# A change to a kernel

A Trainium2 kernel in raw Bass. Each change is traced through the code before it is run; then its result is given, and at the end why.

## The inputs

From the reference program:

~~~python
D_MODEL = 1024
BATCH = 1
SEQ = 1024
DEPTH = 2
GRID_W = 64
CTX_LEN = 256
EPS = 1e-6
F_GROUPS = 4
F_GDIM = 64
F_WIDTH = F_GROUPS * F_GDIM
NA_HEADS = 8
HEAD_DIM = 64
NA_WIDTH = NA_HEADS * HEAD_DIM
NA_WIN_R = 8
NA_WIN_C = 16
ATTN_SCALE = HEAD_DIM ** -0.5
ROPE_BASE = 10000.0
ROPE_HALF = HEAD_DIM // 2
ROPE_PER_AXIS = HEAD_DIM // 4
CONV_WIDTH = 256
CONV_K = 3
N_BRANCH = 3
COL_F = 0
COL_Q = COL_F + F_WIDTH
COL_K = COL_Q + NA_WIDTH
COL_V = COL_K + NA_WIDTH
COL_CX = COL_V + NA_WIDTH
COL_CB = COL_CX + CONV_WIDTH
COL_CC = COL_CB + CONV_WIDTH
COL_G = COL_CC + CONV_WIDTH
IN_WIDTH = COL_G + N_BRANCH * D_MODEL
N_EXPERTS = 16
N_GROUPS = 4
EXPERTS_PER_GROUP = N_EXPERTS // N_GROUPS
TOPK_GROUPS = 1
TOP_K = 2
D_EXPERT = 512
MOE_BLOCK = 128
kernel_name = 'hybrid_fourier_na_conv_grouped_moe_dit'
_drawn_inputs = setup_inputs
def setup_inputs(seed: int = 0) -> dict:
    key = jax.random.key(seed)
    ks = jax.random.split(key, 24)
    D = D_MODEL
    def nrm(k, shape, scale):
        return jax.random.normal(k, shape, jnp.float32) * scale
    return {
        'x': nrm(ks[0], (BATCH, SEQ, D), 1.0),
        'c': nrm(ks[1], (BATCH, D), 1.0),
        'ctx': nrm(ks[2], (BATCH, CTX_LEN, D), 1.0),
        'c_ctx': nrm(ks[3], (D,), 1.0),
        'ada_w': nrm(ks[4], (DEPTH, D, 6 * D), 0.5 * D ** -0.5),
        'ada_b': nrm(ks[5], (DEPTH, 6 * D), 0.02),
        'norm1_g': 1.0 + nrm(ks[6], (DEPTH, D), 0.05),
        'w_in': nrm(ks[7], (DEPTH, D, IN_WIDTH), D ** -0.5),
        'qn_g': 1.0 + nrm(ks[8], (DEPTH, HEAD_DIM), 0.05),
        'kn_g': 1.0 + nrm(ks[9], (DEPTH, HEAD_DIM), 0.05),
        'rpb': nrm(ks[10], (DEPTH, NA_HEADS, 2 * NA_WIN_R - 1, 2 * NA_WIN_C - 1), 0.2),
        'conv_w': nrm(ks[11], (DEPTH, CONV_K, CONV_WIDTH), CONV_K ** -0.5),
        'w_f': nrm(ks[12], (DEPTH, F_WIDTH, D), F_WIDTH ** -0.5),
        'w_na': nrm(ks[13], (DEPTH, NA_WIDTH, D), NA_WIDTH ** -0.5),
        'w_cv': nrm(ks[14], (DEPTH, CONV_WIDTH, D), CONV_WIDTH ** -0.5),
        'w_o': nrm(ks[15], (DEPTH, D, D), D ** -0.5),
        'norm2_g': 1.0 + nrm(ks[16], (DEPTH, D), 0.05),
        'router_w': nrm(ks[17], (D, N_EXPERTS), D ** -0.5),
        'router_b': nrm(ks[18], (N_EXPERTS,), 0.01),
        'w1': nrm(ks[19], (DEPTH, N_EXPERTS, D, D_EXPERT), D ** -0.5),
        'w3': nrm(ks[20], (DEPTH, N_EXPERTS, D, D_EXPERT), D ** -0.5),
        'w2': nrm(ks[21], (DEPTH, N_EXPERTS, D_EXPERT, D), D_EXPERT ** -0.5),
    }
def setup_inputs(seed=0):
    import zlib
    import numpy as np
    out = dict(_drawn_inputs(seed))
    spreads = {}
    factors = {'qn_g': 5.909, 'kn_g': 5.512, 'rpb': 6.499}
    for name, (base, spread) in spreads.items():
        noise = np.random.default_rng([zlib.crc32(name.encode()), seed]).standard_normal(out[name].shape)
        drawn = base * np.exp(spread * noise) if base else spread * noise
        out[name] = __import__('jax').numpy.asarray(drawn.astype(out[name].dtype))
    for name, factor in factors.items():
        out[name] = (out[name] * factor).astype(out[name].dtype)
    return out
~~~

## The kernel

This version passes the check below. Parts that the changes do not touch are left out, as marked.

~~~python
import concourse.bass as bass
from concourse import mybir
from contextlib import ExitStack
import numpy as np
F32 = mybir.dt.float32
F32R = mybir.dt.float32r
I32 = mybir.dt.int32
ALU = mybir.AluOpType
ACT = mybir.ActivationFunctionType
AX = mybir.AxisListType
P = 128
D = 1024
DEPTH = 2
# ... lines 14 to 19 left out
NTX = SEQ // P
NT = (SEQ + CTX) // P
# ... lines 22 to 24 left out
HD = 64
NAW = HEADS * HD
PAIRS = HEADS // 2
# ... lines 28 to 33 left out
LOCAL = KEY_R * KEY_C
# ... lines 35 to 57 left out
A_X = 0
A_H = A_X + NT * D
# ... lines 60 to 70 left out
    def up(self, instruction, by=1):
# ... lines 72 to 76 left out
def hybrid_backbone(nc, a, out):
    with ExitStack() as es:
# ... lines 79 to 93 left out
        state = dict(
            nc=nc, a=a, out=out, banks=banks, wide=wide, vec=vec, mod=mod, scale1=scale1, ident=ident, eps=eps_col,
# ... lines 96 to 179 left out
class Modulations:
    CH = 12
    def __init__(self, s, first, count, weights, rows, order=None):
        self.s, self.weights, self.rows = s, weights, rows
        self.chunks = order or range(first, first + count)
# ... lines 185 to 241 left out
def arrive_and_project(s, layer, last):
    nc, sem, place, part, vec, mod, banks = (s[k] for k in ("nc", "sem", "place", "part", "vec", "mod", "banks"))
    HI, LO, U = part(A_H, NT, KD, P), part(A_X, NT, KD, P), place(A_U, NT, F_WIDTH)
    X, XN = place(A_H, NT, D), place(A_X, NT, D)
# ... lines 246 to 258 left out
    junk = place(at + 2 * D, D)
# ... lines 260 to 272 left out
    sq = s["squares"]
# ... lines 274 to 291 left out
    s_x, s_st = {t: sem(f"x_loaded_{t}") for t in range(NTX if layer else 0, NT)}, [sem(f"stored_{i}") for i in range(4)]
    s_trig, s_tab, s_mm, s_free, s_vc = sem("trig_loaded"), sem("tables"), sem("row_product"), sem("f_rows"), \
        sem("v_rows")
    s_sq, s_ss, s_rt, s_ri, s_xr = sem("q_squared"), sem("q_sums"), sem("q_root"), sem("q_rinv"), sem("q_scaled")
# ... lines 296 to 317 left out
    with nc.Block() as block:
        @block.sync
        def _(sp):
            s["clear_last"](sp)
            if layer == 0:
                def load_x(t):
                    rows = s["a"]["x"][0][t * P:(t + 1) * P] if t < NTX else \
                        s["a"]["ctx"][0][(t - NTX) * P:(t - NTX + 1) * P]
                    sp.dma_start(X[:, t], rows).then_inc(s_x[t], 16)
# ... lines 327 to 343 left out
            else:
# ... lines 345 to 347 left out
                for t in range(NT):
# ... lines 349 to 351 left out
                    if t == 3:
                        for q in range(NTX, NT):
                            sp.dma_start(X[:, q], s["x_rows"][q * P:(q + 1) * P]).then_inc(s_x[q], 16)
# ... lines 355 to 376 left out
        def _(pe):
# ... lines 378 to 461 left out
            for q in range(3):
                m = max(m for m in range(len(second)) if (4 + m) % 8 == q)
                pe.wait_ge(s_xr, m + 1)
                for k in range(KD):
# ... lines 466 to 468 left out
                    cols = slice(q * P, (q + 1) * P)
# ... lines 470 to 473 left out
        def _(act):
# ... lines 475 to 483 left out
            def measure(t):
                if layer:
                    act.wait_ge(s_up, t + 1)
                    act.dma_start(s["x_rows"][t * P:(t + 1) * P], X[:, t]).then_inc(s_xst[t % 4], 16)
                    to = XN[:, t]
                else:
                    act.wait_ge(s_x[t], 16)
                    if t:
                        act.wait_ge(s_x2, t)
                    to = junk
                act.activation(to, X[:, t], ACT.Square, accum_out=sq[:, t:t + 1]).then_inc(s_x2, 1)
                act.wait_ge(s_x2, t + 1)
                act.activation(root[:, t:t + 1], sq[:, t:t + 1], ACT.Sqrt, bias=s["eps"][:, 0:1], scale=1.0 / D)\
# ... lines 497 to 569 left out
            for m, (c, t) in enumerate(second):
# ... lines 571 to 580 left out
                act.activation(sqb[m % 2], banks[(4 + m) % 8][:], ACT.Square).then_inc(s_sq, 1)
                act.wait_ge(s_ss, m + 1)
                act.activation(hroot[:, m % 2], ssum[:, m % 2], ACT.Sqrt, bias=s["eps"][:, 0:1],
                               scale=1.0 / HD).then_inc(s_rt, 1)
        @block.vector
        def _(dve):
# ... lines 587 to 590 left out
            def update(t):
# ... lines 592 to 594 left out
                if t >= NTX:
                    dve.wait_ge(s_x[t], 16)
                dve.wait_ge(s_gy, t + 1)
                dve.tensor_tensor(X[:, t], X[:, t], XN[:, t], ALU.add).then_inc(s_up, 1)
            def scale(t):
# ... lines 600 to 604 left out
                dve.scalar_tensor_tensor(XN[:, t], X[:, t], rstd[:, t:t + 1], gain[w], ALU.mult, ALU.mult)\
                    .then_inc(s_a, 1)
            def norm(t):
                w = t // NTX
                scale(t)
# ... lines 610 to 612 left out
            def leave_turned(t):
                for h in range(2):
                    dve.wait_ge(s_hi, 2 * t + h + 1)
                    at = slice(4 * h, 4 * h + 4)
# ... lines 617 to 621 left out
            if layer == 0:
# ... lines 623 to 630 left out
                dve.memset(s["eps"][:], EPS).then_inc(s_eps, 1)
# ... lines 632 to 635 left out
                for n in range(4):
                    _, w, h = rows[n]
                    dve.wait_ge(s_b, n + 1)
                    cs = slice(h * 512, (h + 1) * 512)
                    dve.tensor_tensor(gain[w][:, cs], banks[n][:], gain1[:, cs], ALU.mult).then_inc(s_gain, 1)
                scale(0)
# ... lines 642 to 678 left out
            for m, (c, t) in enumerate(second):
# ... lines 680 to 687 left out
                dve.wait_ge(s_sq, m + 1)
                if m >= 2:
                    dve.wait_ge(s_rt, m - 1)
                dve.tensor_reduce(ssum[:, b], sqb[b].rearrange("p (h d) -> p h d", d=HD), AX.X,
# ... lines 692 to 744 left out
def conv_branch(s, layer, last):
# ... lines 746 to 769 left out
    s_x, s_g, s_u, s_y = sem("conv_x"), sem("conv_gate"), sem("conv_u"), sem("conv_y")
# ... lines 771 to 778 left out
    with nc.Block() as block:
# ... lines 780 to 795 left out
        def _(pe):
            turn = None
            for n, (j, (t0, tn, _)) in enumerate(work):
# ... lines 799 to 803 left out
                for q in range(3):
                    cols = slice(q * P, (q + 1) * P)
# ... lines 806 to 827 left out
        def _(act):
            for k in range(KD):
                act.activation(whi[1][:, k], wb[:, 1, k], ACT.Copy).then_inc(s_whi, 1)
            for n, (j, (t0, tn, _)) in enumerate(work):
# ... lines 832 to 834 left out
                act.activation(xc[n % 2][:, 0:tn], banks[3 * (n % 2)][:, 0:tn], ACT.Copy).then_inc(s_x, 1)
# ... lines 836 to 839 left out
        def _(dve):
# ... lines 841 to 849 left out
            for n, (j, (t0, tn, off)) in enumerate(work):
                for q in range(3):
                    if q == 2:
                        dve.wait_ge(s_x, n + 1)
# ... lines 854 to 983 left out
def load_queries_and_keys(s, sp, pair, last, q_loaded, k_loaded):
    qs, ks, _ = attention_inputs(s)
    cols = slice(pair * P, (pair + 1) * P)
# ... lines 987 to 993 left out
def load_bias_rows(s, sp, layer, pair, k, loaded):
    to = attention_inputs(s)[2][(pair * 6 + k) % 3]
    for h in range(2):
        c0 = h * (LOCAL + CTX)
        sp.dma_start(to[:, c0:c0 + LOCAL], s["a"]["bias"][layer, pair, k, :, h]).then_inc(loaded, 16)
def attention(s, layer, last):
# ... lines 1000 to 1011 left out
    qs, ks, bias = attention_inputs(s)
# ... lines 1013 to 1056 left out
    with nc.Block() as block:
        @block.sync
        def _(sp):
# ... lines 1060 to 1063 left out
            def load_v(pair, w):
                b, cols = pair % 2, slice(pair * P, (pair + 1) * P)
# ... lines 1066 to 1101 left out
        def _(pool):
            for i in range(3):
                pool.memset(bias[i][:, LOCAL:LOCAL + CTX], 0.0).then_inc(s_zero, 1)
# ... lines 1105 to 1204 left out
        def _(dve):
# ... lines 1206 to 1211 left out
            def add_bias(n):
# ... lines 1213 to 1218 left out
                for h in range(2):
                    if local(n):
# ... lines 1221 to 1223 left out
                        to_add = bias[load % 3][:, h * LOCAL:h * LOCAL + KEYS]
                    else:
                        to_add = bias[0][:, LOCAL:KEYS]
                    dve.tensor_tensor_reduce(out=pr[n % 2][h][:, 0:w], in0=wide[h][:, 0:w], in1=to_add, scale=1.0,
                                             scalar=-3e38, op0=ALU.add, op1=ALU.max,
                                             accum_out=x[:, h:h + 1]).then_inc(s_bi, 1)
# ... lines 1230 to 1275 left out
        def _(act):
# ... lines 1277 to 1284 left out
            def exponentials(n, h):
# ... lines 1286 to 1288 left out
                act.activation(pr[n % 2][h][:, 0:w], pr[n % 2][h][:, 0:w], ACT.Exp, bias=x[:, 2 + h:3 + h],
                               accum_out=x[:, 4 + h:5 + h]).then_inc(s_pr, 1)
# ... lines 1291 to 1296 left out
            def copy_rest(n):
                c = slice(0, 3 * P) if local(n) else slice(2 * P, 3 * P)
# ... lines 1299 to 1558 left out
def mix_and_route(s, layer, last):
    nc, sem, place, vec, mod, banks, part = (s[k] for k in ("nc", "sem", "place", "vec", "mod", "banks", "part"))
    NQ = NTX if last else NT
# ... lines 1562 to 1568 left out
    X, H2 = [place(i * D, D) for i in range(3)], [place((3 + i) * D, D) for i in range(3)]
    mul, add = place(6 * D, 2, D), place(8 * D, 2, D)
    HT2 = [place(A_H + t * D, KD, P) for t in range(NQ)]
    junk = [place(A_H + t * D, D) for t in range(NQ)]
# ... lines 1573 to 1587 left out
    S, M, OH = ([cell(*dims) for _ in range(2)] for dims in ((2, EXP), (2, EXP), (2, 2 * EXP)))
# ... lines 1589 to 1592 left out
    sq, root, rstd, sqh = cell(NT), cell(NT), cell(NT), cell(4)
    sc2 = cell(KD, 2)
    nb, acc, nbr, cmp, cols, before = cell(8), cell(EXP), cell(EXP), cell(EXP), cell(8), cell(EXP)
# ... lines 1596 to 1603 left out
    s_mm, s_t, s_x = sem("out_product"), sem("gated_out"), sem("x_updated")
    s_sq, s_rt, s_r, s_a, s_h2 = sem("squares2"), sem("root2"), sem("rstd2"), sem("rows_scaled2"), sem("h2_ready")
    s_half = sem("half_square")
# ... lines 1607 to 1618 left out
    def order(t, h):
        return 2 * h + t if t < 2 else 2 * t + h
    def updated(t):
        return order(t, 1) + 1
    with nc.Block() as block:
        @block.sync
        def _(sp):
            s["clear_last"](sp)
            def load_x(t):
# ... lines 1628 to 1631 left out
                sp.dma_start(X[t % 3], rows).then_inc(s_xl[t % 3], 16)
            load_x(0)
            for i in range(2):
                rows = slice(4 * i, 4 * i + 4)
# ... lines 1636 to 1643 left out
            for t in range(NQ):
                if t == NQ - 1:
                    if last:
                        sp.wait_ge(s_mm, 2 * NQ)
# ... lines 1648 to 1652 left out
                sp.wait_ge(s_x, updated(t))
                to = s["out"][0] if last else s["x_rows"]
                sp.dma_start(to[t * P:(t + 1) * P], X[t % 3]).then_inc(s_xst[t % 3], 16)
                sp.wait_ge(s_h2, t + 1 if t < NQ - 1 else NQ + 1)
                sp.dma_start(s["h2_rows"][t * P:(t + 1) * P], H2[t % 3]).then_inc(s_hst[t % 3], 16)
                if t + 3 < NQ:
# ... lines 1659 to 1668 left out
            for q in range(3):
                sp.wait_ge(s_xst[q], 16 * len(range(q, NQ, 3)))
                sp.wait_ge(s_hst[q], 16 * len(range(q, NQ, 3)))
        @block.tensor
        def _(pe):
# ... lines 1674 to 1682 left out
            def product(t, h):
                n = order(t, h)
# ... lines 1685 to 1694 left out
            def turn(t):
                pe.wait_ge(s_h2, t + 1)
                if t == 0:
                    pe.wait_ge(s_bc, len(broadcasts))
                else:
                    pe.wait_ge(s_tc, 2 * t)
                for h in range(2):
                    if t == NQ - 1 and h:
                        pe.wait_ge(s_h2, NQ + 1)
                    for j in range(4):
                        mm = pe.transpose(banks[4 + h][:, j * P:(j + 1) * P],
                                          H2[t % 3][:, (4 * h + j) * P:(4 * h + j + 1) * P], s["ident"][:])
                    mm.then_inc(s_tn, 1)
            def logits(t):
                if t == 0:
                    pe.wait_ge(s_ld, 64)
                elif t % 2 == 0:
                    pe.wait_ge(s_sg, t // 2)
                pe.wait_ge(s_tc, 2 * t + 2)
                at = t % 2 * EXP
                for k in range(KD):
                    mm = pe.matmul(banks[6][:, at:at + EXP], HT2[t][:, k, :], rw[:, k, :], start=k == 0,
                                   stop=k == KD - 1)
                mm.then_inc(s_lg, 1)
            def rank(p):
                if p == 0:
                    pe.wait_ge(s_one, 1)
                    pe.wait_ge(s_zero, 1)
                else:
                    pe.wait_ge(s_rk, p)
                    pe.wait_ge(s_ms, p)
                pe.wait_ge(s_m, p + 1)
                pe.matmul(banks[7][:, 0:2 * EXP], tri, M[p % 2].rearrange("p t e -> p (t e)"), start=True, stop=False)
                pe.matmul(banks[7][:, EXP:2 * EXP], ones, M[p % 2][:, 0], start=False, stop=False)
                pe.matmul(banks[7][:, 0:2 * EXP].rearrange("p (t e) -> p t e", e=EXP), ones,
                          MS[(p + 1) % 2].unsqueeze(1).broadcast_to([P, 2, EXP]), start=False, stop=True)\
                    .then_inc(s_pp, 1)
            for n in range(2 * NW):
                broadcast(n)
            product(0, 0)
            product(1, 0)
            for n in range(2 * NW, 6 * NW):
                broadcast(n)
            product(0, 1)
            product(1, 1)
            turn(0)
            for i in range(2, NQ + 3):
                if i < NQ:
                    product(i, 0)
                if i - 2 < NQ:
                    logits(i - 2)
                if i % 2 == 0 and i >= 4:
                    rank(i // 2 - 2)
                if i < NQ:
                    product(i, 1)
                if i - 1 < NQ:
                    turn(i - 1)
            pe.wait_ge(s_sg, NQ // 2)
            pe.wait_ge(s_ms, NQ // 2)
            pe.matmul(banks[6][0:EXP, 32:33], MS[(NQ // 2 - 1) % 2], ones[:, 0:1], start=True, stop=True).then_inc(s_cnt, 1)
            pe.wait_ge(s_nb, 1)
            pe.matmul(banks[4][:, 0:EXP], nb[0:EXP, 0:1].broadcast_to([EXP, P]), upto[0:EXP], start=True, stop=True)\
                .then_inc(s_up, 1)
            pe.wait_ge(s_cols, 1)
            for j in range(2):
                mm = pe.matmul(banks[5][0:1, j * P:(j + 1) * P], cols[:, j:j + 1], s["ident"][:], start=True, stop=True)
            mm.then_inc(s_row, 1)
        @block.scalar
        def _(act):
            def round_weights(h, k):
                if h and k % 4 == 0:
                    act.wait_ge(s_w[k // 4], 16)
                act.activation(whi[h][:, k], wo[h][:, k], ACT.Copy).then_inc(s_whi, 1)
            def round_merged(t):
                act.activation(MHI[:, t], MERGED[:, :, t * P:(t + 1) * P], ACT.Copy).then_inc(s_mhi, 1)
            def copy_turned(t):
                for h in range(2):
                    act.wait_ge(s_tn, 2 * t + h + 1)
                    act.activation(HT2[t][:, 4 * h:4 * h + 4].rearrange("p a b -> p (a b)"), banks[4 + h][:], ACT.Copy)\
                        .then_inc(s_tc, 1)
            def score(p):
                act.wait_ge(s_lg, 2 * p + 2)
                if p >= 2:
# ... lines 1778 to 1796 stand in the diff
                act.activation(sqh[:, 3:4], s["eps"][:, 0:1], ACT.Sigmoid)
            def norm(t):
                act.wait_ge(s_x, updated(t))
                act.activation(junk[t], X[t % 3], ACT.Square, accum_out=sq[:, t:t + 1]).then_inc(s_sq, 1)
                act.wait_ge(s_sq, t + 1)
                act.activation(root[:, t:t + 1], sq[:, t:t + 1], ACT.Sqrt, bias=s["eps"][:, 0:1], scale=1.0 / D)\
                    .then_inc(s_rt, 1)
            def copy_rows(n):
                v, w, h = broadcasts[n]
                act.wait_ge(s_b, n + 1)
                act.activation((g1, mul, add)[v][:, w, h * 512:(h + 1) * 512], banks[4 + n % 4][:], ACT.Copy)\
                    .then_inc(s_bc, 1)
            round_merged(0)
            for k in range(KD):
                round_weights(0, k)
            round_merged(1)
            for n in range(6 * NW):
                copy_rows(n)
            for k in range(KD):
                round_weights(1, k)
            round_merged(2)
            norm(0)
            for i in range(1, NQ + 2):
                if 3 <= i + 1 < NQ:
# ... lines 1821 to 1832 stand in the diff
            def do(instruction):
                step.up(instruction)
                dve.wait_ge(s_c, step.now())
            def leave_weights(h, k):
                dve.wait_ge(s_whi, h * KD + k + 1)
                dve.tensor_tensor(wlo[h][:, k], wo[h][:, k], whi[h][:, k].bitcast(F32), ALU.subtract)\
                    .then_inc(s_wlo, 1)
            def update(t, h):
                n, cs = order(t, h), slice(h * 512, (h + 1) * 512)
                dve.wait_ge(s_mm, n + 1)
                if n >= 2:
                    dve.wait_ge(s_x, n - 1)
                dve.tensor_tensor(tmp[n % 2], banks[n % 4][:], g1[:, t // NTX, cs], ALU.mult).then_inc(s_t, 1)
                if h == 0:
                    dve.wait_ge(s_xl[t % 3], 16 * (t // 3 + 1))
                dve.wait_ge(s_t, n + 1)
                dve.tensor_tensor(X[t % 3][:, cs], X[t % 3][:, cs], tmp[n % 2], ALU.add).then_inc(s_x, 1)
            def norm(t):
                w = t // NTX
                dve.wait_ge(s_rt, t + 1)
                dve.reciprocal(rstd[:, t:t + 1], root[:, t:t + 1]).then_inc(s_r, 1)
                dve.wait_ge(s_r, t + 1)
                if t >= 3:
                    dve.wait_ge(s_hst[t % 3], 16 * (t // 3))
                    dve.wait_ge(s_tn, 2 * (t - 2))
                parts = 2 if t == NQ - 1 else 1
                for h in range(parts):
                    cs = slice(h * D // parts, (h + 1) * D // parts)
                    dve.scalar_tensor_tensor(H2[t % 3][:, cs], X[t % 3][:, cs], rstd[:, t:t + 1], mul[:, w, cs],
                                             ALU.mult, ALU.mult).then_inc(s_a, 1)
                    dve.wait_ge(s_a, t + h + 1)
                    dve.tensor_tensor(H2[t % 3][:, cs], H2[t % 3][:, cs], add[:, w, cs], ALU.add).then_inc(s_h2, 1)
            def per_tile(x, n):
                return x.unsqueeze(2).broadcast_to([P, 2, n])
            def mark_groups(p):
                Sc = S[p % 2]
                dve.wait_ge(s_sg, p + 1)
                do(dve.tensor_tensor(SB, Sc, vec[:, V_RB:V_RB + EXP].unsqueeze(1).broadcast_to([P, 2, EXP]), ALU.add))
                g = SB.rearrange("p t (g e) -> p (t g) e", e=4)
                do(dve.tensor_tensor(hi, g[:, :, 0:2], g[:, :, 2:4], ALU.max))
                do(dve.tensor_tensor(both, g[:, :, 0:2], g[:, :, 2:4], ALU.add))
                do(dve.tensor_tensor(top, hi[:, :, 0], hi[:, :, 1], ALU.add))
                do(dve.tensor_tensor(mark, both[:, :, 0], both[:, :, 1], ALU.max))
                do(dve.tensor_tensor(top, top, mark, ALU.max))
                top2, mark2 = (x.rearrange("p (t g) -> p t g", g=4) for x in (top, mark))
                do(dve.tensor_reduce(one, top2, AX.X, ALU.max))
                do(dve.tensor_tensor(mark2, top2, per_tile(one, 4), ALU.is_equal))
                do(dve.tensor_tensor(mark2, mark2, desc[:, 0:4].unsqueeze(1).broadcast_to([P, 2, 4]), ALU.mult))
                do(dve.tensor_reduce(one, mark2, AX.X, ALU.max))
                do(dve.tensor_tensor(mark2, mark2, per_tile(one, 4), ALU.not_equal))
                do(dve.scalar_tensor_tensor(g, mark.unsqueeze(2).broadcast_to([P, 8, 4]), NEG, g, ALU.mult, ALU.add))
            def choose(p):
                to = OH[p % 2]
                for j in range(2):
                    chosen = to[:, j].rearrange("p (t e) -> p t e", e=EXP)
                    do(dve.tensor_reduce(one, SB, AX.X, ALU.max))
                    do(dve.tensor_tensor(T1, SB, per_tile(one, EXP), ALU.is_equal))
                    do(dve.tensor_tensor(T1, T1, desc.unsqueeze(1).broadcast_to([P, 2, EXP]), ALU.mult))
                    do(dve.tensor_reduce(one, T1, AX.X, ALU.max))
                    do(dve.tensor_tensor(chosen, T1, per_tile(one, EXP), ALU.is_equal))
                    if j == 0:
                        do(dve.scalar_tensor_tensor(SB, chosen, 2 * NEG, SB, ALU.mult, ALU.add))
                if p >= 2:
                    dve.wait_ge(s_pp, p - 1)
                dve.tensor_tensor(M[p % 2].rearrange("p t e -> p (t e)"), to[:, 0], to[:, 1], ALU.add).then_inc(s_m, 1)
            def weigh(p):
                Sc, to = S[p % 2], OH[p % 2]
                do(dve.tensor_tensor(T2, Sc.rearrange("p t e -> p (t e)").unsqueeze(1).broadcast_to([P, 2, 2 * EXP]),
                                     to, ALU.mult))
                do(dve.tensor_reduce(wd.rearrange("p j t -> p (j t)"), T2.rearrange("p j (t e) -> p (j t) e", e=EXP),
                                     AX.X, ALU.add))
                do(dve.tensor_tensor(fd[:, 0], wd[:, 0], wd[:, 1], ALU.add))
                do(dve.reciprocal(fd[:, 1], fd[:, 0]))
                dve.tensor_tensor(infof[:, 2 * p:2 * p + 2, :, 1].rearrange("p t j -> p j t"), wd,
                                  fd[:, 1].unsqueeze(1).broadcast_to([P, 2, 2]), ALU.mult).then_inc(s_wt, 1)
                dve.wait_ge(s_m, p + 1)
                if p:
                    dve.wait_ge(s_pp, p)
                    dve.wait_ge(s_ms, p)
                do(dve.tensor_tensor(MS[p % 2], MS[(p + 1) % 2], M[p % 2][:, 0], ALU.add))
                dve.tensor_tensor(MS[p % 2], MS[p % 2], M[p % 2][:, 1], ALU.add).then_inc(s_ms, 1)
            def locate(p):
# ... lines 1915 to 1920 left out
                do(dve.tensor_reduce(fd.rearrange("p j t -> p (j t)"), T2.rearrange("p j (t e) -> p (j t) e", e=EXP),
                                     AX.X, ALU.add))
# ... lines 1923 to 1944 left out
            for i in range(2, NQ + 3):
                if i < NQ:
                    update(i, 0)
                if i - 1 < NQ - 1:
# ... lines 1949 to 1951 left out
                if i < NQ:
# ... lines 1953 to 1955 left out
                if i == NQ - 1:
# ... lines 1957 to 1964 left out
            dve.tensor_reduce(nb[0:EXP, 0:1], SB[0:EXP, 0, 0:NT], AX.X, ALU.add).then_inc(s_nb, 1)
# ... lines 1966 to 1971 left out
            do(dve.tensor_reduce(cols[:, 2:3], cmp, AX.X, ALU.add))
            do(dve.tensor_scalar(T1[:, 0], acc, acc[:, EXP - 1:EXP], None, ALU.is_lt))
            do(dve.tensor_reduce(cols[:, 3:4], T1[:, 0], AX.X, ALU.add))
            do(dve.tensor_tensor(T1[:, 0], cmp, nbr, ALU.mult))
            do(dve.tensor_reduce(cols[:, 4:5], T1[:, 0], AX.X, ALU.add))
# ... lines 1977 to 1989 left out
        def _(pool):
            def leave_merged(t):
                pool.wait_ge(s_mhi, t + 1)
                at = slice(t * P, (t + 1) * P)
# ... lines 1994 to 2004 left out
            for i in range(2, NQ + 3):
                if i + 1 < NQ:
# ... lines 2007 to 2010 left out
            pool.wait_ge(s_sent, 32 * NQ)
def experts(s, layer, last):
# ... lines 2013 to 2064 left out
    with nc.Block() as block:
# ... lines 2066 to 2206 left out
        def _(act):
# ... lines 2208 to 2250 left out
            def copy_y(r, b):
                act.wait_ge(s_is[b], r * 16 + 32)
                for h in range(2):
                    act.wait_ge(s_y, r * 4 + (2 * b + h + 3))
                    act.activation(yb[b][:, h * 512:(h + 1) * 512], banks[6 + h][:], ACT.Copy, scale=weight[b])\
# ... lines 2256 to 2284 left out
        def _(dve):
            dve.sem_inc(s_split, 2 * PIECES)
            def split_weights(e, n, i):
                b, at = slot_of(n), slice(i * PK, (i + 1) * PK)
# ... lines 2289 to 2295 left out
            for half in range(2):
                at = slice(4 * half, 4 * half + 4)
# ... lines 2298 to 2314 left out
            if not last:
                raw_at, hi_at = w_rows_at()
                pieces = [(0, F_WIDTH, slice(0, KD))] + [(3, NAW, slice(k, k + 4)) for k in (0, 4)]
# ... lines 2318 to 2333 left out
        def _(pool):
            pool.sem_inc(s_g, 1)
            pool.sem_inc(s_xl, 2)
            def leave_turned(half, b, n):
                pool.wait_ge(s_xh, n * 4 + (2 * half + 6))
                at = slice(4 * half, 4 * half + 4)
# ... lines 2340 to 2464 left out
def kernel(**inputs):
# ... lines 2466 to 2498 left out
    bias = table[:, :, _bias_places()].reshape(DEPTH, PAIRS, 2, 6, P, LOCAL).transpose(0, 1, 3, 4, 2, 5)
    w13 = np.stack([arr(n).reshape(DEPTH, EXP, KD, P, DE).transpose(0, 1, 3, 2, 4) for n in ("w1", "w3")], 3)
    data = dict(
# ... lines 2502 to 2504 left out
        w_gates=np.concatenate(parts, 3), bias=bias,
# ... lines 2506 to 2520 left out
~~~

## The check

Each version is built for the chip and then run in the instruction-level simulator with its race detector on. The run must end, and the outputs must be finite and agree with the reference within bounds. A version can fail by a data race, a semaphore race, a deadlock, NaN or inf, wrong values, a read of memory that it has not written, or a refusal by the build. The simulator fills memory that was never written with NaN and refuses most reads of bytes that still belong to an earlier tile.

## Change 1, to the kernel above

~~~diff
--- before.py
+++ after.py
@@ -1778,19 +1778,20 @@
                     act.wait_ge(s_wt, p - 1)
                 act.activation(S[p % 2].rearrange("p t e -> p (t e)"), banks[6][:, 0:2 * EXP], ACT.Sigmoid)\
                     .then_inc(s_sg, 1)
-            def norm_last():
+            def square_half(h):
+                t, cs = NQ - 1, slice(h * 512, (h + 1) * 512)
+                act.wait_ge(s_x, order(t, h) + 1)
+                act.activation(junk[t - 1 + h][:, cs], X[t % 3][:, cs], ACT.Square, accum_out=sqh[:, h:h + 1]).then_inc(s_sq, 1)
+                act.wait_ge(s_sq, t + h + 1)
+            def norm_first_half():
                 t = NQ - 1
                 act.activation(sqh[:, 2:3], s["eps"][:, 0:1], ACT.Sqrt)
-                for h in range(2):
-                    cs = slice(h * 512, (h + 1) * 512)
-                    act.wait_ge(s_x, order(t, h) + 1)
-                    act.activation(junk[t][:, cs], X[t % 3][:, cs], ACT.Square, accum_out=sqh[:, h:h + 1])\
-                        .then_inc(s_sq, 1)
-                    if h == 0:
-                        act.wait_ge(s_sq, t + 1)
-                        act.activation(sq[:, t:t + 1], sqh[:, 0:1], ACT.Identity, bias=s["eps"][:, 0:1],
-                                       scale=1.0 / D).then_inc(s_half, 1)
-                act.wait_ge(s_sq, t + 2)
+                square_half(0)
+                act.activation(sq[:, t:t + 1], sqh[:, 0:1], ACT.Identity, bias=s["eps"][:, 0:1], scale=1.0 / D)\
+                    .then_inc(s_half, 1)
+            def norm_second_half():
+                t = NQ - 1
+                square_half(1)
                 act.wait_ge(s_half, 1)
                 act.activation(root[:, t:t + 1], sqh[:, 1:2], ACT.Sqrt, bias=sq[:, t:t + 1], scale=1.0 / D)\
                     .then_inc(s_rt, 1)
@@ -1821,12 +1822,14 @@
                     round_merged(i + 1)
                 if i % 2 and i >= 3:
                     score(i // 2 - 1)
+                if i == NQ - 1:
+                    norm_first_half()
                 if i - 1 < NQ:
                     copy_turned(i - 1)
                 if i < NQ - 1:
                     norm(i)
                 elif i == NQ - 1:
-                    norm_last()
+                    norm_second_half()
         @block.vector
         def _(dve):
             step = Count(s_c)
~~~

### Trace

1. The diff, in order.
   - `norm_last` is removed. Its two passes become `square_half(h)`, called from `norm_first_half` and `norm_second_half`. These touch `X[t % 3]`, `sqh`, `sq`, `root`, `junk`, and the semaphores `s_x`, `s_sq`, `s_half`, `s_rt`.
   - The Square target for half 0 moves from `junk[t]` columns 0:512 to `junk[t - 1]` columns 0:512. Half 1 keeps `junk[t]` columns 512:1024.
   - Each half now waits on its own `s_sq` increment, with thresholds `t + 1` and `t + 2`.
   - In the ScalarE loop, `norm_first_half()` at `i == NQ - 1` comes after `score` and before `copy_turned(i - 1)`. `norm_second_half()` stands where `norm_last()` stood.

2. The function boundaries come first. The printed line after the hunk, `act.activation(sqh[:, 3:4], s["eps"][:, 0:1], ACT.Sigmoid)`, now ends `norm_second_half`. It writes `sqh` column 3, which no printed line reads. The `sqh[:, 2:3]` Sqrt is a similar dummy, now ahead of the first half. Both fit `cell(4)`. All operands of the moved activations have the same kinds and shapes as before, so no operand is newly illegal.

3. Counts of `s_sq`, with NQ = 10 (t = 9). `norm(0)` to `norm(8)` give 9 increments. Half 0 brings 10 and waits `t + 0 + 1 = 10`. Half 1 brings 11 and waits `9 + 1 + 1 = 11`. With NQ = 8 (t = 7) there are 7, then 8 and 9, against waits 8 and 9. All increments come from ScalarE in program order, and each is waited for before the next, so no other increment can satisfy a threshold. `s_half` rises once and is waited for at 1. `s_rt` gets NQ increments, matching `dve.wait_ge(s_rt, t + 1)` at t = NQ - 1.

4. Does `junk[t - 1]` collide with live data? The lines are `HT2 = [place(A_H + t * D, KD, P) ...]` and `junk = [place(A_H + t * D, D) ...]`, so `junk[8]` and `HT2[8]` are the same bytes. Half 0 now writes the first 512 words of `HT2[8]`, that is `HT2[8][:, 0:4]`, which `logits(8)` later reads. From `norm(8)` on, the accessors of these bytes in this stage are:
   - `norm(8)` at i = 8 writes all of `junk[8]`, then `act.wait_ge(s_sq, 9)`. That write is finished before i = 9.
   - `norm_first_half` at i = 9 writes columns 0:512, then waits `s_sq >= 10`. That write is also finished.
   - `copy_turned(8)` follows and writes `HT2[8][:, 0:4]` and `[:, 4:8]`, incrementing `s_tc` to 17 and 18.
   - `logits(8)` on TensorE waits `s_tc >= 2 * 8 + 2 = 18`.

   The junk is therefore overwritten before it is read. The write-after-write on ScalarE is held by a completion wait rather than by issue order alone. The reverse order, squares landing after `copy_turned(8)`, would give wrong logits, but the call stands before `if i - 1 < NQ: copy_turned(i - 1)`. With NQ = 8 the same holds for `junk[6]` and `HT2[6]`, with `s_tc >= 14`.

5. Could an older tenant of `A_H + 8 * D` still be in use by TensorE or gpsimd when half 0 writes? `norm(8)` already wrote the whole range one trip earlier, after `s_x >= updated(8) = 18`. The new write comes later and waits `s_x >= order(9, 0) + 1 = 19`. It adds no earlier touch of those bytes than the one present in the kernel.

   Half 1 writes `junk[9][:, 512:1024]` after `s_x >= 20` and after `copy_turned(8)`, the same point as before. The first half of `junk[9]` is now written by no Square; `copy_turned(9)` at i = 10 writes it as `HT2[9][:, 0:4]`. `logits(9)` waits `s_tc >= 20`. The bytes that `copy_turned(9)` rewrites in columns 512:1024 were squared under the `s_sq >= 11` wait, so that pair is ordered too.

6. Can the earlier wait deadlock? ScalarE now blocks at i = 9 on `s_x >= 19` before issuing `copy_turned(8)`. The question is whether update (9, 0) needs anything from `copy_turned(8)`, going backwards:
   - VectorE: `update(9, 0)` stands before the `i - 1 < NQ - 1` branch. It waits `s_mm >= 19`, `s_x >= 17` and `s_xl[0] >= 16 * 4`.
   - TensorE: `product(9, 0)` is first in trip i = 9, before `logits(7)`, `product(9, 1)` and `turn(8)`. Before it, trip 8 runs `logits(6)` (`s_tc >= 14`), `rank(2)` and `turn(7)` (`s_tc >= 14`, `s_h2 >= 8`). The value 14 comes from `copy_turned(6)`, which ScalarE issues at i = 7.
   - `rank(2)` needs `s_m >= 3`, from `choose(2)`, which needs `s_sg >= 3`, from `score(2)` at ScalarE trip 7.
   - VectorE norm of tile 7 waits `s_rt >= 8` (ScalarE trip 7) and `s_tn >= 10` (`turn(4)`).
   - The rounding for tile 9, `round_merged(i + 1)`, was issued at i = 8.
   - The load of X tile 9 follows the store of tile 6, whose `s_x >= updated(6) = 14` and `s_h2 >= 7` are long past.

   None needs `s_tc` above 16 or anything issued after the new wait. The waits inside `product` and the placement of VectorE's marking are left out. Marking of pair 3 would need `score(3)`, which at i = 9 still precedes `norm_first_half` and needs `logits(7)`, with `s_tc >= 16` from `copy_turned(7)` at trip 8. That `logits(7)` comes after `product(9, 0)` on TensorE, so no loop through the new position appears.

7. Trip NQ = 8, i = 7: `score(2)` precedes, `update(7, 0)` gives `s_x = 15`, and the wait is `order(7, 0) + 1 = 15`. `turn(5)` on trip 6 needs `s_tc >= 10`, from `copy_turned(4)` at trip 5. The chain has the same form and closes.

8. After the wait, does the second half hang? `copy_turned(8)` needs `s_tn >= 18`, hence `turn(8)`, hence `s_h2 >= 9`, from VectorE's norm of tile 8, which waits `s_rt >= 9` from ScalarE trip 8. `turn(8)` also needs `s_tc >= 16`, already given. The second half then waits `s_x >= 20`. This is the order that `norm_last` already had for its half 1.

9. Reading half of X while VectorE writes the other: half 0 reads `X[0][:, 0:512]` after `s_x >= 19`, and `update(9, 1)` writes columns 512:1024. The ranges are disjoint. VectorE's scaling of tile 9 writes `H2`, not X.

10. Scalar chain: Identity reads `sqh[:, 0:1]` after `s_sq >= 10`; the final Sqrt reads `sqh[:, 1:2]` after `s_sq >= 11` and `sq[:, 9:10]` after `s_half >= 1`. The Trainium skill's VectorE page warns that a ScalarE accumulator used as the next op's operand is read stale without a semaphore; both reads have one. The formula, (sum0/D + eps) + sum1/D under the root, is unchanged.

11. Weighing. The riskiest new access is the Square into `junk[NQ - 2]`, which aliases `HT2[NQ - 2]`. It is closed by `act.wait_ge(s_sq, t + h + 1)` ahead of `copy_turned(NQ - 2)`, and by the `s_tc` wait in `logits`. The next risk is the earlier `s_x` wait, whose visible chain depends on nothing behind it. No fault was found, and a pass is forecast, with a small reserve for the omitted waits.

Verdict before the run: it passes the check (chance of passing: 92 in 100).

### Result

The version passed the check. It also gave the right result on a Trainium2 chip.

## Why change 1 passed

A near version failed with a data race:

~~~text
RaceCondition: Single-core race (core 0)
WRITE(place_19456_1024_8793) without proper synchronization with prior op READ(part_10240_10240_49) which is PE instruction #5380, but this WRITE is only synchronized with PE instructions through #5378.
Prior Instruction I-9645 :  PE Matmult out=[dt.float32@wide1_set+512:[[1024, 128], [1, 512]]] in=[dt.float32r@part_40960_4096_8772_set:[[4096, 128], [1, 512]], dt.float32r@part_10240_10240_49_set+9216:[[10240, 128], [1, 128]]] start_tensor_calc=False stop_tensor_calc=False tile_size=(128, 128) tile_position=(0, 0) 
[cut]
~~~

From that version to this one:

~~~diff
--- before.py
+++ after.py
@@ -1782,5 +1782,5 @@
                 t, cs = NQ - 1, slice(h * 512, (h + 1) * 512)
                 act.wait_ge(s_x, order(t, h) + 1)
-                act.activation(junk[t][:, cs], X[t % 3][:, cs], ACT.Square, accum_out=sqh[:, h:h + 1]).then_inc(s_sq, 1)
+                act.activation(junk[t - 1 + h][:, cs], X[t % 3][:, cs], ACT.Square, accum_out=sqh[:, h:h + 1]).then_inc(s_sq, 1)
                 act.wait_ge(s_sq, t + h + 1)
             def norm_first_half():
~~~

The danger is where the early half-0 Square puts its throwaway output. With NQ = 10 it runs at t = 9 after `act.wait_ge(s_x, order(t, h) + 1)`, which is `s_x >= 19`. That follows `product(9, 0)` but not `product(9, 1)`.

The near version wrote `junk[t]`. The message names a write to `place_19456_1024` and an unordered PE read of `part_10240_10240` at +9216, which is the same address, 10240 + 9216 = 19456. The PE output is `wide1_set+512`; that is likely bank 3, the bank of `product(9, 1)` (`order(9, 1)` = 19, 19 % 4 = 3). The buffer read is likely `MHI` tile 9, whose declaration is left out.

The line that differs writes `junk[t - 1 + h]`, so half 0 goes to `junk[8]`. `norm(8)` already wrote there after `s_x >= 18`, which covers `product(8, 1)`. `act.wait_ge(s_sq, t + h + 1)` then finishes the Square before `copy_turned(8)` refills those bytes. Half 1 uses `junk[9]` only after `s_x >= 20`.

In the passing kernel before the change, `norm_last()` came after `copy_turned(8)`, whose `s_tn >= 18` follows `turn(8)`, issued after `product(9, 1)`. The rule, that a scratch write must be ordered after every read of its bytes, comes from the message. The changed version's chip run gave the right result.

The trace in hindsight. Step 5 decided it: the early write "adds no earlier touch of those bytes than the one present in the kernel". Recounted, `norm(8)` waits for 18 and half 0 for 19. Steps 4 and 5 together close `junk[8]`, though neither names the reader that makes `junk[9]` unsafe at that point, and step 11 ranks the `HT2` alias as riskiest.



Step 6 rested on left-out waits inside `product` and on the left-out placement of the marking. The pass settles that they form no cycle.

To carry over. When a scratch write that shares bytes with an operand is moved earlier, check that the wait now in front of it covers the last matmul reading those bytes, not just the matmul that produced its input.
